# A change to a kernel

A Trainium2 kernel in raw Bass. Each change is traced through the code before it is run; then its result is given, and at the end why.

## The inputs

From the reference program:

~~~python
D_MODEL = 1024
BATCH = 1
SEQ = 1024
DEPTH = 2
DEC_BATCH = 8
DEC_SEQ = 8
PAST_LEN = 8192
PAGE_SIZE = 128
N_HEADS = 4
DQK = D_MODEL // (2 * N_HEADS)
DV = D_MODEL // N_HEADS
QK_WIDTH = N_HEADS * DQK
V_WIDTH = N_HEADS * DV
GATE_RANK = 16
GATE_TAU = 16.0
D_FF = -(-8 * D_MODEL // (3 * 256)) * 256
CHUNK = 64
EPS = 1e-6
FORGET_BIAS = 3.0
N_MLSTM = (DEPTH + 1) // 2
N_GLA = DEPTH // 2
MLSTM_IN = 2 * QK_WIDTH + 2 * V_WIDTH + 2 * N_HEADS
GLA_IN = 2 * QK_WIDTH + 2 * V_WIDTH + GATE_RANK
SPLIT_MAIN = [QK_WIDTH, 2 * QK_WIDTH, 2 * QK_WIDTH + V_WIDTH, 2 * QK_WIDTH + 2 * V_WIDTH]
kernel_name = "hybrid_mlstm_gla_decoder_step"
_drawn_inputs = setup_inputs
def setup_inputs(seed: int = 0) -> dict:
    key = jax.random.key(seed)
    ks = jax.random.split(key, 24)
    f32 = jnp.float32
    nrm = lambda k, shape, s: jax.random.normal(k, shape, f32) * s
    gain = lambda k, shape: 1.0 + nrm(k, shape, 0.05)
    return {
        "x_prompt": nrm(ks[0], (BATCH, SEQ, D_MODEL), 1.0),
        "x_sample": nrm(ks[1], (DEC_BATCH, DEC_SEQ, D_MODEL), 1.0),
        "state_mlstm_C": nrm(ks[2], (N_MLSTM, DEC_BATCH, N_HEADS, DQK, DV), 0.1),
        "state_mlstm_n": nrm(ks[3], (N_MLSTM, DEC_BATCH, N_HEADS, DQK), 0.5),
        "state_mlstm_m": nrm(ks[4], (N_MLSTM, DEC_BATCH, N_HEADS), 1.0),
        "state_gla_S": nrm(ks[5], (N_GLA, DEC_BATCH, N_HEADS, DQK, DV), 0.1),
        "g_pre_mix": gain(ks[6], (DEPTH, D_MODEL)),
        "g_post_mix": gain(ks[7], (DEPTH, D_MODEL)),
        "g_pre_ffn": gain(ks[8], (DEPTH, D_MODEL)),
        "g_post_ffn": gain(ks[9], (DEPTH, D_MODEL)),
        "w_in_mlstm": nrm(ks[10], (N_MLSTM, D_MODEL, MLSTM_IN), D_MODEL ** -0.5),
        "b_i_mlstm": nrm(ks[11], (N_MLSTM, N_HEADS), 0.1),
        "b_f_mlstm": FORGET_BIAS + nrm(ks[12], (N_MLSTM, N_HEADS), 0.5),
        "g_head_mlstm": gain(ks[13], (N_MLSTM, V_WIDTH)),
        "w_out_mlstm": nrm(ks[14], (N_MLSTM, V_WIDTH, D_MODEL), V_WIDTH ** -0.5),
        "w_in_gla": nrm(ks[15], (N_GLA, D_MODEL, GLA_IN), D_MODEL ** -0.5),
        "w_gate2_gla": nrm(ks[16], (N_GLA, GATE_RANK, QK_WIDTH), GATE_RANK ** -0.5),
        "b_gate_gla": nrm(ks[17], (N_GLA, QK_WIDTH), 0.1),
        "g_head_gla": gain(ks[18], (N_GLA, V_WIDTH)),
        "w_out_gla": nrm(ks[19], (N_GLA, V_WIDTH, D_MODEL), V_WIDTH ** -0.5),
        "w_ffn_gate": nrm(ks[20], (DEPTH, D_MODEL, D_FF), D_MODEL ** -0.5),
        "w_ffn_up": nrm(ks[21], (DEPTH, D_MODEL, D_FF), D_MODEL ** -0.5),
        "w_ffn_down": nrm(ks[22], (DEPTH, D_FF, D_MODEL), D_FF ** -0.5),
    }
def setup_inputs(seed=0):
    import zlib
    import numpy as np
    out = dict(_drawn_inputs(seed))
    spreads = {}
    factors = {}
    for name, (base, spread) in spreads.items():
        noise = np.random.default_rng([zlib.crc32(name.encode()), seed]).standard_normal(out[name].shape)
        drawn = base * np.exp(spread * noise) if base else spread * noise
        out[name] = __import__('jax').numpy.asarray(drawn.astype(out[name].dtype))
    for name, factor in factors.items():
        out[name] = (out[name] * factor).astype(out[name].dtype)
    return out
~~~

## The kernel

This version passes the check below. Parts that the changes do not touch are left out, as marked.

~~~python
from contextlib import ExitStack
import numpy as np
import concourse.bass as bass
from concourse import mybir
F32 = mybir.dt.float32
F32R = mybir.dt.float32r
U32 = mybir.dt.uint32
ALU = mybir.AluOpType
ACT = mybir.ActivationFunctionType
P = 128
D = 1024
KD = D // P
SEQ = 1024
NB, DS = 8, 8
TS = NB * DS
T = SEQ + TS
L = 128
NC = SEQ // L
H = 4
# ... lines 20 to 24 left out
QK_SCALE = float(P) ** -0.5
# ... lines 26 to 30 left out
NT = (512, 576)
# ... lines 32 to 40 left out
NPROJ = 25
NW = 3
class Unit:
    def __init__(self, kind, layer, blk, i, j=0):
# ... lines 45 to 50 stand in the diff
class Norm:
    def __init__(self, n, sub, blk, mixed):
        self.n, self.sub, self.blk, self.mixed = n, sub, blk, mixed
        self.post = None if sub < 0 else (V_POST_MIX if sub % 2 == 0 else V_POST_FFN) + KD * (sub // 2)
        self.pre = None if sub == 3 else (V_PRE_MIX if sub % 2 else V_PRE_FFN) + KD * ((sub + 1) // 2)
class Plan:
    def __init__(self):
        self.units = []
        self.at = {}
        self.norms = [Norm(n, *f) for n, f in enumerate((
            (-1, 0, 0), (-1, 1, 0), (0, 0, 4), (0, 1, 9), (1, 0, 9), (2, 0, 13), (1, 1, 13), (2, 1, 18), (3, 0, 18), (3, 1, 18)))]
# ... lines 62 to 83 left out
        self.at[u.kind, u.layer, u.blk, u.i, u.j] = len(self.units)
# ... lines 85 to 91 left out
    def ffn(self, layer, blk):
        U = lambda kind, i, j=0: Unit(kind, layer, blk, i, j)
        out = [U("G", 0), U("U", 0), U("G", 1), U("U", 1)]
        for b in range(PAIRS - 1):
            out += [U("G", 2 * b + 2), U("D", b, 0), U("D", b, 1), U("U", 2 * b + 2), U("G", 2 * b + 3), U("U", 2 * b + 3)]
        return out + [U("D", PAIRS - 1, 0), U("D", PAIRS - 1, 1)]
    def banks(self):
        at, n = 0, 0
# ... lines 100 to 106 stand in the diff
                mine = range(at, at + NG[u.blk])
                vacated = {}
                for b in mine:
                    if held[b]:
                        vacated[held[b][0]] = max(vacated.get(held[b][0], 0), held[b][1])
                counts[by] += 1
                u.groups.append(Group(n, at, vacated, counts[by]))
                for b in mine:
                    held[b] = (by, counts[by])
                at = (at + NG[u.blk]) % 4
                n += 1
    def tag(self, unit, *tag):
        self.units[unit].tags.append(tag)
def schedule(plan):
    at, units = plan.at, plan.units
# ... lines 122 to 126 left out
    def norm(sub, blk, u, posts=(), pres=()):
# ... lines 128 to 133 left out
        if pres:
            u = beside(u + 1)
            tag(u, "rstd", n, 1)
        for k0, k1 in pres:
            u = beside(u + 1)
            tag(u, "pre", n, k0, k1)
        return u
    ones = [(k, k + 1) for k in range(KD)]
# ... lines 142 to 147 stand in the diff
        u += 1
    tag(u, "rstd", 1, 1)
    for k0, k1 in twos:
        u += 1
        tag(u, "pre", 1, k0, k1)
# ... lines 153 to 241 left out
def order(plan):
    count = {"sum": 0, "rstd": 0, "post": 0, "pre": 0}
    N = plan.norms
    seen = []
    def take(what, n):
        count[what] += 1
        if n not in seen:
# ... lines 249 to 255 stand in the diff
            N[n].sum0 = take("sum", n)
        if u.kind == "D" and u.i == PAIRS - 1 and u.j == 0:
            n = plan.norm[2 * u.layer + 1, u.blk].n
            N[n].sum0 = take("sum", n)
        for t in u.tags:
            if t[0] == "sumx" and t[2] == 0:
                N[t[1]].sum1 = take("sum", t[1])
            if t[0] == "rstd":
# ... lines 264 to 273 left out
def wait(eng, sem, value):
    if value > 0:
        eng.wait_ge(sem, value)
# ... lines 277 to 279 left out
def memory(nc, ctx):
    g = Program()
    g.ps = ctx.enter_context(nc.psum_tensor("ps", [P, 8, 512], F32))
    def sb(name, shape, dt=F32):
        return ctx.enter_context(nc.sbuf_tensor(name, shape, dt))
    g.region = sb("region", [P, REGION // 4])
    base = nc.sbuf_base - REGION
    g.HH = [sb(f"HH{b}", [P, KD, NT[b]], F32R) for b in range(2)]
    g.HL = [sb(f"HL{b}", [P, KD, NT[b]], F32R) for b in range(2)]
    g.Y = [sb(f"Y{b}", [P, KD, NT[b]]) for b in range(2)]
# ... lines 290 to 294 left out
    g.E = sb("evicted", [P, 3, NT[1]])
# ... lines 296 to 298 left out
    g.avg = sb("avg", [P, P])
    g.vec = sb("vec", [P, NVEC])
    g.eps = sb("eps", [P, 1])
    g.mask = sb("mask", [P, L])
    g.mask8 = sb("mask8", [TS, TS])
    g.bmr = sb("batch_rows", [TS, NB])
    g.lmask = sb("level_masks", [P, NLV + 1, L], U32)
    g.reset = sb("reset", [P, L + TS])
    g.negi = sb("negi", [H, H])
    g.bi = sb("bias_if", [H, 2])
    g.W2 = sb("w_gate2", [16, H * P])
    g.NAT = sb("per_token", [P, NC + 1, 3 * H])
    g.DEC = sb("decay", [P, NC + NB, H])
    g.MP = sb("m_before", [H, NC + NB])
    g.DL = sb("declog", [H, NC + NB])
    g.DD = sb("decdiag", [H, NC + NB, H])
    g.NS = sb("n_columns", [P, (NB + 1) * H])
# ... lines 316 to 318 left out
    at = {"n": 0, "m": 0, "l": 0}
# ... lines 320 to 327 left out
    n.xs = piece("n", "xs", [P, KD, NT[1]])
    n.R = piece("n", "rstd", [P, NT[1]])
    n.acc = piece("n", "sum", [P, NT[1]])
# ... lines 331 to 349 left out
    x.KD = piece("l", "k_decayed", [P, H, L])
# ... lines 351 to 360 left out
    g.PT = nc.dram_tensor("proj_scratch", [28, P, T], F32, kind="Internal").ap()
    g.UW = nc.dram_tensor("row_scratch", [2, H, T], F32, kind="Internal").ap()
    g.XD = nc.dram_tensor("x_scratch", [KD, P, T], F32, kind="Internal").ap()
    return g
# ... lines 365 to 371 stand in the diff
    "masked", "decays", "q_ready", "k_ready", "scores", "k_copied", "v_copied", "num", "kv", "small", "sq_ready",
    "ln_ready", "est", "yn", "state_added", "y_turned", "y_gated", "y_hi", "y_lo",
    "args", "level_exp", "level_ready", "level_done", "merged", "eb", "kd_arg", "kd_exp", "kd_ready", "cleared",
# ... lines 375 to 381 stand in the diff
    for name, n in RINGS:
        s[name] = [nc.alloc_semaphore(f"{name}{j}") for j in range(n)]
    every = [x for v in s.values() for x in (v if isinstance(v, list) else [v])]
    ps = g.ps
# ... lines 386 to 388 left out
    def bank(b, blk):
        return ps[:, b:b + NG[blk], 0:GW[blk]]
    def toks(blk):
        return slice(T0[blk], T0[blk] + NT[blk])
# ... lines 393 to 408 left out
    before = None
    for u in units:
        u.hid0 = n_hid
        if u.kind in "PG":
            u.after_p = u.kind == "G" and before == "P"
            before = u.kind
# ... lines 415 to 418 left out
        if u.kind == "U":
# ... lines 420 to 423 left out
    for u in units:
        if u.kind == "P" and u.i >= 17:
            gained += 1
            u.gained = gained
# ... lines 428 to 434 stand in the diff
            if t[0] == "rstd":
                n += 1
    def rstds_by(layer, blk):
        first = CHUNKS[blk][0]
        name = "ma" if layer == 0 else "la"
        return next(v for (i, t), v in rstds_before.items() if t == (name, first) and units[i].layer == layer)
    SUM = lambda i, k: 8 * i + k
    with nc.Block() as block:
        @block.sync
        def _(sp):
            def load(n):
                u = units[n]
                wait(sp, s["w_lo"], n - NW + 1)
                sp.dma_start(g.wst[:, n % NW, :], weight(u)).then_inc(s["w_landed"][n % NW], 16)
# ... lines 449 to 455 stand in the diff
                    sp.wait_ge(s["x_stored"], 16 * (6 + KD))
                wait(sp, s["y_lo"], N.mixed)
                src = a["xT"] if N.sub <= 0 else g.XD
                sp.dma_start(g.n.xs[:, :, 0:NT[b]], src[:, :, toks(b)].rearrange("k p t -> p k t")
                             ).then_inc(s["xs_landed"], 16)
            def post(n, k0, k1):
                N = norms[n]
                b = N.blk
                if N.pre is None:
                    for k in range(k0, k1):
                        sp.wait_ge(s["x_added"], SUM(N.post0, k + 1))
                        sp.dma_start(a["yT"][k, :, toks(b)], g.n.xs[:, k, 0:NT[b]]).then_inc(
                            s["x_stored" if N.blk == 0 else "y_stored"], 16)
                elif k1 == KD:
                    sp.wait_ge(s["x_added"], SUM(N.post0, KD))
                    sp.dma_start(g.XD[:, :, toks(b)].rearrange("k p t -> p k t"), g.n.xs[:, :, 0:NT[b]]
                                 ).then_inc(s["x_stored"], 16)
            def evicted(u):
                if u.kind != "P" or u.i == 0:
                    return
# ... lines 476 to 482 stand in the diff
                for j in range(3):
                    sp.wait_ge(s["stored"][j], 16 * unit("P", layer, blk, i).stores[j])
            def rows(blk, j):
                if j != 2:
                    return
                Y = g.Y[blk]
                sp.wait_ge(s["gate_dve"], 13 * blk + 8)
                sp.dma_start(g.UW[0, :, toks(blk)], Y[0:H, 5, :]).then_inc(s["rows_stored"], 16)
                sp.wait_ge(s["gate_act"], 5 * blk + 4)
                sp.dma_start(g.UW[1, :, toks(blk)], Y[0:H, 2, :]).then_inc(s["rows_stored"], 16)
                if blk:
                    sp.dma_start(a["m_prompt"], Y[0:H, 4, 511:512]).then_inc(s["m_stored"], 16)
# ... lines 495 to 517 left out
            def region_free(layer, blk):
                n = {(0, 0): 1, (0, 1): 2, (1, 0): 4, (1, 1): 6}[layer, blk]
                sp.wait_ge(s["norm_lo"], SUM(norms[n].pre0, 8))
# ... lines 521 to 537 left out
            def lgate(blk, h):
                sp.wait_ge(s["b_cum"], 4 * blk + h + 1)
                sp.dma_start(g.PT[24 + h, :, toks(blk)], g.Y[blk][:, 3 + h, :]).then_inc(s["b_stored"], 16)
# ... lines 541 to 566 left out
            def c_load(layer, st):
                half, b = divmod(st, NB)
                if 4 * layer + st // 4:
                    sp.wait_ge(s["c_stored"][st % 4], 16 * (4 * layer + st // 4))
                src = C_in[layer].rearrange("l b h d v -> (l b) d h v")[b, :, 2 * half:2 * half + 2, :]
                CS = (g.x if layer else g.m).CS
                sp.dma_start(CS[:, st % 4, :, 0:DV], src).then_inc(s["c_landed"][st % 4], 16)
            def state_out(layer):
                sp.wait_ge(s["state_added"], NC * (layer + 1))
                dst = a["S_prompt" if layer else "C_prompt"].rearrange("l b h d v -> (l b d) h v")
                sp.dma_start(dst, g.C[:, :, 0:DV]).then_inc(s["outs"], 16)
# ... lines 578 to 589 left out
            def ss(layer, st):
                half, b = divmod(st, NB)
                sp.wait_ge(s["b_added"], 16 * layer + st + 1)
                dst = C_out[layer].rearrange("l b h d v -> (l b) d h v")[b, :, 2 * half:2 * half + 2, :]
                CS = (g.x if layer else g.m).CS
                sp.dma_start(dst, CS[:, st % 4, :, 0:DV]).then_inc(s["c_stored"][st % 4], 16)
                if st >= 1 and st + 3 < 16:
                    c_load(layer, st + 3)
            def sh(layer, half):
                if layer == 0 and half:
                    sp.wait_ge(s["n_saved"], 17)
                    sp.dma_start(a["n_out"], g.NS[:, :]).then_inc(s["outs"], 16)
# ... lines 602 to 623 stand in the diff
                    load(n + 3)
                evicted(u)
                for t in u.tags:
                    if t[0] in steps:
                        steps[t[0]](*t[1:])
            sp.wait_ge(s["y_stored"], 16 * KD)
            sp.wait_ge(s["x_stored"], 16 * (6 + KD))
            sp.wait_ge(s["outs"], 48)
# ... lines 632 to 638 stand in the diff
                whi, wlo = g.whi[:, n % NW, :], g.wlo[:, n % NW, :]
                W = GW[blk]
                for q, k in enumerate(ks):
                    if ready is not None:
                        pe.wait_ge(s["norm_lo"], ready + q + 1)
                    for m, (w, x) in enumerate(((wlo, hi), (whi, hi), (whi, lo))):
                        for t in range(NG[blk]):
                            mm = pe.matmul(ps[:, grp.bank + t, 0:W], wsl(w, k), x[:, k, t * W:(t + 1) * W],
                                           start=(q == 0 and m == 0), stop=(q == len(ks) - 1 and m == 2))
                mm.then_inc(s["groups"], 1)
            def free(grp):
                for by, count in grp.vacated.items():
                    pe.wait_ge(s["left_act" if by == "act" else "left_dve"], count)
            def dense(n, u):
                b = u.blk
                pe.wait_ge(s["w_lo"], n + 1)
                if u.kind == "D":
                    if u.j == 0:
                        pe.wait_ge(s["hid_lo_ready"], unit("U", u.layer, b, 2 * u.i + 1).hid)
# ... lines 658 to 670 left out
            def rstd(n, which):
                N = norms[n]
                i, r = (N.sum1, N.rstd1) if which else (N.sum0, N.rstd0)
                b = N.blk
                pe.wait_ge(s["summed"], SUM(i, 8))
                wait(pe, s["rstd_steps"], 5 * r)
                wait(pe, s["y_gated"], N.mixed)
                for t in range(NG[b]):
                    mm = pe.matmul(ps[:, M0 + t, 0:GW[b]], g.avg[:, :], g.n.acc[:, t * GW[b]:(t + 1) * GW[b]],
                                   start=True, stop=True)
                mm.then_inc(s["means"], 1)
            def mgates(blk, j):
                if j != 3:
                    return
                Y = g.Y[blk]
# ... lines 686 to 695 left out
            def ma(c):
                n = SIZE(c)
                if c in (0, 4):
                    pe.wait_ge(s["rstd_steps"], 5 * rstds_by(0, BLOCK(c)))
# ... lines 700 to 747 left out
            def lgate(blk, h):
                b = blk
                Y = g.Y[b]
                if h == 0:
                    pe.wait_ge(s["left_act"], unit("P", 1, b, 0).groups[0].ev)
# ... lines 753 to 759 left out
            def la(c):
                n = SIZE(c)
                if c in (0, 4):
                    pe.wait_ge(s["rstd_steps"], 5 * rstds_by(1, BLOCK(c)))
# ... lines 764 to 813 left out
            def ss(layer, st):
# ... lines 815 to 832 left out
                pe.wait_ge(s["c_landed"][st % 4], 16 * (4 * layer + st // 4 + 1))
# ... lines 834 to 836 left out
                for i in range(2):
                    mm = pe.matmul(ps[0:TS, M0 + i, 0:W], x.QB[:, st % 2, i, :], x.CS[:, st % 4, i, :],
                                   start=False, stop=(b == NB - 1))
                mm.then_inc(s["b_inter"], 1)
                pe.wait_ge(s["kb"], i0 + 1)
                wait(pe, s["b_added"], i0)
                for i in range(2):
                    mm = pe.matmul(ps[:, M0 + 2 + i, 0:W], x.KB[:, st % 2, i, :], x.V[0:TS, 2 * half + i, :],
                                   start=True, stop=True)
# ... lines 846 to 854 stand in the diff
                        steps[t[0]](*t[1:])
        @block.scalar
        def _(act):
            table = {"now": None}
            def exps():
                if table["now"] != "exp":
                    act.preload_act_table_set("natural_log_exp_and_others")
                    table["now"] = "exp"
            def hi(n):
                act.wait_ge(s["w_landed"][n % NW], 16 * (n // NW + 1))
                if n >= NW:
                    act.wait_ge(s["groups"], units[n - NW].groups[-1].n + 1)
                act.activation(g.whi[:, n % NW, :], g.wst[:, n % NW, :], ACT.Copy).then_inc(s["w_hi"], 1)
            def square(i, k, src, b):
                j = SUM(i, k)
                wait(act, s["summed"], j - 1)
                dst = g.n.sq[:, j % 2, 0:NT[b]]
                act.activation(grouped(dst, b) if src.shape != dst.shape else dst, src, ACT.Square
                               ).then_inc(s["squared"], 1)
            def evict(u):
# ... lines 875 to 880 stand in the diff
                                       ).then_inc(s["left_act"], 1)
                        return
                    wait(act, s["stored"][u.slot], 16 * u.before[u.slot])
                    wait(act, s["hid_lo_ready"], u.hid0)
                    func, scale = ACT.Copy, 1.0
                    if (u.layer == 0 and 5 <= u.i < 9) or (u.layer == 1 and 1 <= u.i < 5):
                        scale = QK_SCALE
                    if u.i >= 17:
                        func = ACT.Silu if u.layer else ACT.Sigmoid
                        table["now"] = "gate"
                    act.activation(grouped(g.E[:, u.slot, 0:NT[b]], b), bank(grp.bank, b), func, scale=scale
                                   ).then_inc(s["left_act"], 1)
                elif u.kind == "W":
                    grp = u.groups[0]
                    N = plan.norm[2 * u.layer, b]
                    act.wait_ge(s["groups"], grp.n + 1)
# ... lines 897 to 905 left out
                    act.activation(grouped(g.Y[b][:, u.i, :], b), bank(grp.bank, b), ACT.Copy).then_inc(s["left_act"], 1)
                elif u.kind == "G":
                    grp = u.groups[0]
                    c = u.i % 2
                    act.wait_ge(s["groups"], grp.n + 1)
                    if u.after_p:
                        for j in range(3):
                            act.wait_ge(s["stored"][j], 16 * u.stores[j])
                    if u.i < 2:
                        wait(act, s["hid_lo_ready"], u.hid0 - u.i)
                    else:
                        act.wait_ge(s["left_dve"], unit("U", u.layer, b, u.i - 2).groups[0].ev)
                    act.activation(grouped(g.E[:, c, 0:NT[b]], b), bank(grp.bank, b), ACT.Silu).then_inc(s["left_act"], 1)
                    table["now"] = "silu"
                elif u.kind == "U":
                    act.wait_ge(s["left_dve"], u.groups[0].ev)
                    act.activation(g.hh[:, u.i % 2, 0:NT[b]], g.E[:, 2, 0:NT[b]], ACT.Copy).then_inc(s["hid_hi_ready"], 1)
                elif u.i == PAIRS - 1:
                    N = plan.norm[2 * u.layer + 1, b]
                    for q in range(4):
                        act.wait_ge(s["left_dve"], u.groups[q].ev)
# ... lines 927 to 933 stand in the diff
                N = norms[n]
                r = N.rstd1 if which else N.rstd0
                b = N.blk
                exps()
                act.wait_ge(s["means"], r + 1)
                act.activation(grouped(g.n.acc[:, 0:NT[b]], b), bank(M0, b), ACT.Ln, bias=g.eps[:, 0:1]
                               ).then_inc(s["rstd_steps"], 1)
                act.wait_ge(s["rstd_steps"], 5 * r + 1)
                act.activation(g.n.R[:, 0:NT[b]], g.n.acc[:, 0:NT[b]], ACT.Exp, scale=-0.5).then_inc(s["rstd_steps"], 1)
            def post(n, k0, k1):
                N = norms[n]
                if N.pre is None:
                    return
                for k in range(k0, k1):
                    act.wait_ge(s["x_added"], SUM(N.post0, k + 1))
                    square(N.sum1, k, g.n.xs[:, k, 0:NT[N.blk]], N.blk)
            def pre(n, k0, k1):
# ... lines 951 to 957 stand in the diff
                d, e = 13 * blk, 5 * blk
                if j == 0:
                    exps()
                    act.wait_ge(s["gate_dve"], d + 3)
                    act.activation(Y[0:H, 3, :], Y[0:H, 2, :], ACT.Abs).then_inc(s["gate_act"], 1)
                    act.wait_ge(s["gate_act"], e + 1)
                    act.activation(Y[0:H, 3, :], Y[0:H, 3, :], ACT.Exp, scale=-1.0).then_inc(s["gate_act"], 1)
                    act.wait_ge(s["gate_act"], e + 2)
                    act.activation(Y[0:H, 3, :], Y[0:H, 3, :], ACT.Ln, bias=1.0).then_inc(s["gate_act"], 1)
                elif j == 2:
                    exps()
                    act.wait_ge(s["gate_dve"], d + 10)
                    act.activation(Y[0:H, 2, :], Y[0:H, 2, :], ACT.Exp).then_inc(s["gate_act"], 1)
# ... lines 971 to 1015 left out
            def rms(n, h0, h1, sq, ln, est, count):
# ... lines 1017 to 1020 left out
                act.activation(g.SM[0:n, 5, h0:h1], g.SM[0:n, 4, h0:h1], ACT.Exp, scale=-0.5).then_inc(est, 1)
            def y_high(c, layer):
                n, b = SIZE(c), BLOCK(c)
                TT = (g.x if layer else g.m).TT
                if c in (0, 4):
                    act.wait_ge(s["groups"], unit("P", layer, b, 24).groups[0].n + 1)
                act.wait_ge(s["y_gated"], 9 * layer + c + 1)
                act.activation(g.HH[b][:, :, AT(c):AT(c) + n], TT[:, :, 0:n], ACT.Copy).then_inc(s["y_hi"], 1)
            def me(c):
                y_high(c, 0)
            def lgate(blk, h):
                Y = g.Y[blk]
# ... lines 1033 to 1036 left out
                act.activation(grouped(Y[:, 1, :], blk), bank(M0 + 2, blk), ACT.Abs,
                               bias=g.vec[:, V_BGATE + h:V_BGATE + h + 1]).then_inc(s["z_abs"], 1)
                act.wait_ge(s["z_abs"], i + 1)
                act.activation(Y[:, 1, :], Y[:, 1, :], ACT.Exp, scale=-1.0).then_inc(s["z_log"], 1)
                act.wait_ge(s["z_log"], 2 * i + 1)
                act.activation(Y[:, 1, :], Y[:, 1, :], ACT.Ln, bias=1.0).then_inc(s["z_log"], 1)
# ... lines 1043 to 1050 left out
            def lx(c):
# ... lines 1052 to 1061 left out
                act.activation(x.QW[:, :, 0:n], B, ACT.Exp, scale=ITAU).then_inc(s["eb"], 1)
                act.wait_ge(s["kd_arg"], c + 1)
                act.activation(x.KD[:, :, 0:n], x.KD[:, :, 0:n], ACT.Exp, scale=ITAU).then_inc(s["kd_exp"], 1)
# ... lines 1065 to 1068 left out
            def la(c):
# ... lines 1070 to 1072 left out
                act.activation(x.KW[0:n, :, :], heads(2)[0:n], ACT.Copy).then_inc(s["k_copied"], 1)
# ... lines 1074 to 1087 left out
            def sh(layer, half):
# ... lines 1089 to 1096 left out
                for q in range(2):
                    h = 2 * half + q
                    scale = 1.0 if layer else g.SM[0:TS, 2, h:h + 1]
                    ins = act.activation(x.YN[0:TS, h, :], ps[0:TS, M0 + q, 0:DV], ACT.Square, scale=scale,
                                         accum_out=g.SM[0:TS, 3, h:h + 1])
                ins.then_inc(s["half_sq"], 1)
                rms(TS, 2 * half, 2 * half + 2, s["half_sq"], s["half_ln"], s["half_est"], i + 1)
# ... lines 1104 to 1121 stand in the diff
            def lo(n):
                dve.wait_ge(s["w_hi"], n + 1)
                dve.tensor_tensor(g.wlo[:, n % NW, :], g.wst[:, n % NW, :], g.whi[:, n % NW, :].bitcast(F32),
                                  ALU.subtract).then_inc(s["w_lo"], 1)
            def add_square(i, k, b):
                j = SUM(i, k)
                acc, sq = g.n.acc[:, 0:NT[b]], g.n.sq[:, j % 2, 0:NT[b]]
                dve.wait_ge(s["squared"], j + 1)
                if k == 0:
                    dve.tensor_copy(acc, sq).then_inc(s["summed"], 1)
                else:
                    dve.wait_ge(s["summed"], j)
# ... lines 1134 to 1141 stand in the diff
                elif u.kind == "W":
                    add_square(plan.norm[2 * u.layer, b].sum0, u.i, b)
                elif u.kind == "U":
                    grp = u.groups[0]
                    pr = g.E[:, 2, 0:NT[b]]
                    dve.wait_ge(s["groups"], grp.n + 1)
                    dve.wait_ge(s["left_act"], unit("G", u.layer, b, u.i).groups[0].ev)
                    wait(dve, s["hid_lo_ready"], u.hid - 1)
                    dve.tensor_tensor(grouped(pr, b), bank(grp.bank, b), grouped(g.E[:, u.i % 2, 0:NT[b]], b), ALU.mult
                                      ).then_inc(s["left_dve"], 1)
                    dve.wait_ge(s["hid_hi_ready"], u.hid)
                    dve.tensor_tensor(g.hl[:, u.i % 2, 0:NT[b]], pr, g.hh[:, u.i % 2, 0:NT[b]].bitcast(F32),
                                      ALU.subtract).then_inc(s["hid_lo_ready"], 1)
                elif u.kind == "D":
                    N = plan.norm[2 * u.layer + 1, b]
                    for q, grp in enumerate(u.groups):
# ... lines 1158 to 1160 left out
                        Y = grouped(g.Y[b][:, m, :], b)
                        dve.wait_ge(s["groups"], grp.n + 1)
                        if u.i == 0:
                            dve.tensor_copy(Y, bank(grp.bank, b)).then_inc(s["left_dve"], 1)
                        else:
                            dve.tensor_tensor(Y, bank(grp.bank, b), Y, ALU.add).then_inc(s["left_dve"], 1)
# ... lines 1167 to 1170 left out
            def sumx(n, k0, k1):
                for k in range(k0, k1):
                    add_square(norms[n].sum1, k, norms[n].blk)
            def rstd(n, which):
                N = norms[n]
                r = N.rstd1 if which else N.rstd0
                b = N.blk
                acc, R = g.n.acc[:, 0:NT[b]], g.n.R[:, 0:NT[b]]
                dve.wait_ge(s["rstd_steps"], 5 * r + 2)
                dve.scalar_tensor_tensor(acc, R, -0.5, R, ALU.mult, ALU.mult).then_inc(s["rstd_steps"], 1)
                dve.wait_ge(s["rstd_steps"], 5 * r + 3)
# ... lines 1182 to 1194 stand in the diff
                                             ).then_inc(s["scaled"], 1)
                    dve.wait_ge(s["scaled"], SUM(N.post0, k + 1))
                    dve.tensor_tensor(xs, xs, Y, ALU.add).then_inc(s["x_added"], 1)
                if N.pre is not None:
                    for k in range(k0, k1):
                        add_square(N.sum1, k, b)
            def pre(n, k0, k1):
                N = norms[n]
                b = N.blk
                R = g.n.R[:, 0:NT[b]]
                def low(k):
                    dve.wait_ge(s["norm_hi"], SUM(N.pre0, k + 1))
                    dve.tensor_tensor(g.HL[b][:, k, :], g.n.t[:, k % 2, 0:NT[b]], g.HH[b][:, k, :].bitcast(F32),
                                      ALU.subtract).then_inc(s["norm_lo"], 1)
                for k in range(k0, k1):
                    wait(dve, s["norm_lo"], SUM(N.pre0, k - 1))
                    dve.scalar_tensor_tensor(g.n.t[:, k % 2, 0:NT[b]], g.n.xs[:, k, 0:NT[b]],
                                             g.vec[:, N.pre + k:N.pre + k + 1], R, ALU.mult, ALU.mult
                                             ).then_inc(s["normed"], 1)
                    if k > k0:
                        low(k - 1)
                low(k1 - 1)
            def mgates(blk, j):
                Y = g.Y[blk]
# ... lines 1219 to 1227 left out
                    return row[:, 0:512].rearrange("p (c t) -> p c t", t=L)
                def by_batch(row):
                    return row[:, 512:576].rearrange("p (c t) -> p c t", t=DS)
                MPc = g.MP[:, c0:c0 + 4]
# ... lines 1232 to 1238 stand in the diff
                elif j == 1:
                    if blk == 0:
                        dve.memset(g.MP[:, 0:1], 0.0)
                    dve.wait_ge(s["gate_act"], 5 * blk + 3)
                    step(dve.scalar_tensor_tensor(Z, Z, 0.0, T1, ALU.min, ALU.subtract))
                    for q in range(4):
                        ins = dve.tensor_tensor_scan(T1[:, q * L:(q + 1) * L], g.reset[0:H, 0:L], Z[:, q * L:(q + 1) * L],
                                                     0.0, ALU.mult, ALU.add)
# ... lines 1247 to 1288 left out
            def ma(c):
# ... lines 1290 to 1299 left out
                dve.tensor_tensor(A, A, mask[:, :].unsqueeze(1).to_broadcast([n, H, n]), ALU.add).then_inc(s["masked"], 1)
                dve.wait_ge(s["wi_landed"], 16 * (c + 1))
                dve.wait_ge(s["qk_landed"], 16 * (c + 1))
                dve.tensor_tensor(m.QW[:, :, 0:n], m.QK[:, 0:H, 0:n], m.QW[:, :, 0:n], ALU.mult).then_inc(s["q_ready"], 1)
                dve.wait_ge(s["s_ready"], c + 1)
                dve.wait_ge(s["decays"], c + 1)
                dve.tensor_tensor(A, heads(3, n)[0:n], A, ALU.mult).then_inc(s["scores"], 1)
            def denominator(n, c, den, h0, h1, sem, base):
                SM = lambda r: g.SM[0:n, r, h0:h1]
                dve.tensor_copy(SM(0), den).then_inc(sem, 1)
                dve.wait_ge(sem, base + 1)
                dve.scalar_tensor_tensor(SM(1), SM(0), -1.0, SM(0), ALU.mult, ALU.max).then_inc(sem, 1)
# ... lines 1312 to 1315 left out
            def mb(c):
# ... lines 1317 to 1320 left out
                SM = lambda r: g.SM[:, r, :]
# ... lines 1322 to 1325 left out
            def scale_rows(n, h0, h1, sem, base):
                SM = lambda r: g.SM[0:n, r, h0:h1]
                dve.tensor_scalar(SM(6), SM(3), 1.0 / DV, EPS, ALU.mult, ALU.add)
                dve.tensor_tensor(SM(2), SM(2), SM(5), ALU.mult)
                dve.scalar_tensor_tensor(SM(7), SM(5), -0.5, SM(5), ALU.mult, ALU.mult).then_inc(sem, 1)
                dve.wait_ge(sem, base + 1)
                dve.tensor_tensor(SM(6), SM(7), SM(6), ALU.mult).then_inc(sem, 1)
                dve.wait_ge(sem, base + 2)
                dve.scalar_tensor_tensor(SM(7), SM(6), 1.5, SM(2), ALU.add, ALU.mult).then_inc(sem, 1)
# ... lines 1335 to 1341 left out
            def y_gate(c, layer):
# ... lines 1343 to 1350 left out
                dve.tensor_tensor(g.HL[b][:, :, AT(c):AT(c) + n], TT, g.HH[b][:, :, AT(c):AT(c) + n].bitcast(F32),
                                  ALU.subtract).then_inc(s["y_lo"], 1)
            def me(c):
                y_gate(c, 0)
            def lgate(blk, h):
                Y = g.Y[blk]
                i = 4 * blk + h
                dve.wait_ge(s["z_ready"], i + 1)
                dve.tensor_scalar(grouped(Y[:, 2, :], blk), bank(M0 + 2, blk), g.vec[:, V_BGATE + h:V_BGATE + h + 1], 0.0,
                                  ALU.add, ALU.min).then_inc(s["z_min"], 1)
                dve.wait_ge(s["z_log"], 2 * i + 2)
                dve.wait_ge(s["z_min"], i + 1)
                dve.tensor_tensor(Y[:, 2, :], Y[:, 2, :], Y[:, 1, :], ALU.subtract).then_inc(s["b_summed"], 1)
# ... lines 1364 to 1373 left out
            def level_args(c, v0, v1):
                x, n = g.x, SIZE(c)
                B = x.QK[:, 2 * H:3 * H, 0:n]
                for v in range(v0, v1):
# ... lines 1378 to 1384 left out
                    dve.tensor_tensor(halves(X, w, 1), halves(B, w, 1), mid, ALU.subtract).then_inc(s["args"], 1)
# ... lines 1386 to 1396 left out
            def lx(c):
# ... lines 1398 to 1416 left out
                dve.tensor_tensor(x.QW[:, :, 0:n], x.QW[:, :, 0:n], q, ALU.mult).then_inc(s["q_ready"], 1)
                dve.wait_ge(s["kd_exp"], c + 1)
                dve.tensor_tensor(x.KD[:, :, 0:n], x.KD[:, :, 0:n], k, ALU.mult).then_inc(s["kd_ready"], 1)
# ... lines 1420 to 1457 left out
            def gla_rows(n, h0, h1, sem, base):
                SM = lambda r: g.SM[0:n, r, h0:h1]
                dve.tensor_scalar(SM(6), SM(3), 1.0 / DV, EPS, ALU.mult, ALU.add)
                dve.scalar_tensor_tensor(SM(7), SM(5), -0.5, SM(5), ALU.mult, ALU.mult).then_inc(sem, 1)
                dve.wait_ge(sem, base + 1)
                dve.tensor_tensor(SM(6), SM(7), SM(6), ALU.mult).then_inc(sem, 1)
                dve.wait_ge(sem, base + 2)
                dve.scalar_tensor_tensor(SM(7), SM(6), 1.5, SM(5), ALU.add, ALU.mult).then_inc(sem, 1)
# ... lines 1466 to 1468 left out
            def prepare(layer, st):
# ... lines 1470 to 1476 left out
                if not layer:
                    wait(dve, s["b_inter"], i0 - 3)
                    col = b * H + 2 * half
                    dve.tensor_copy(x.CS[:, st % 4, :, DV:DV + 1], g.NS[:, col:col + 2].unsqueeze(2)).then_inc(s["n_ready"], 1)
# ... lines 1481 to 1492 left out
            def ss(layer, st):
# ... lines 1494 to 1509 left out
                if not layer:
                    dve.wait_ge(s["b_added"], i0 + 1)
                    col = b * H + 2 * half
                    dve.tensor_copy(g.NS[:, col:col + 2].unsqueeze(2), x.CS[:, st % 4, :, DV:DV + 1]).then_inc(s["n_saved"], 1)
            def sh(layer, half):
# ... lines 1515 to 1519 left out
                else:
# ... lines 1521 to 1525 left out
                    if half:
                        dve.wait_ge(s["state_added"], NC)
                        dve.tensor_copy(g.NS[:, NB * H:].unsqueeze(2), g.C[:, :, DV:DV + 1]).then_inc(s["n_saved"], 1)
                for q in range(2):
                    ins = dve.tensor_scalar(x.YN[0:TS, h0 + q, :], ps[0:TS, M0 + q, 0:DV], g.SM[0:TS, 7, h0 + q:h0 + q + 1],
                                            None, ALU.mult)
                ins.then_inc(s["half_yn"], 1)
# ... lines 1533 to 1550 stand in the diff
OUTS = [("yT", (KD, P, T)), ("C_prompt", (1, 1, 4, 128, 256)), ("n_out", (P, (NB + 1) * H)), ("m_prompt", (H, 1)),
        ("S_prompt", (1, 1, 4, 128, 256)), ("C_sample", (1, 8, 4, 128, 256)), ("m_sample", (H, NB)),
        ("S_sample", (1, 8, 4, 128, 256))]
def constants():
# ... lines 1555 to 1559 left out
    after = np.where(s <= l, 0.0, NEG).astype(f)
# ... lines 1561 to 1571 left out
def layout(v):
# ... lines 1573 to 1580 left out
        for at, part in extra:
# ... lines 1582 to 1590 left out
    vec = np.concatenate([np.asarray(v[n]).reshape(-1, P) for n in (
# ... lines 1592 to 1625 left out
~~~

## The check

Each version is built for the chip and then run in the instruction-level simulator with its race detector on. The run must end, and the outputs must be finite and agree with the reference within bounds. A version can fail by a data race, a semaphore race, a deadlock, NaN or inf, wrong values, a read of memory that it has not written, or a refusal by the build. The simulator fills memory that was never written with NaN and refuses most reads of bytes that still belong to an earlier tile.

## Change 1, to the kernel above

~~~diff
--- before.py
+++ after.py
@@ -45,6 +45,7 @@
         self.kind, self.layer, self.blk, self.i, self.j = kind, layer, blk, i, j
         self.groups = []
         self.tags = []
+        self.late = kind == "P" and layer == 0 and blk == 0
 class Group:
     def __init__(self, n, bank, vacated, ev):
         self.n, self.bank, self.vacated, self.ev = n, bank, vacated, ev
@@ -100,7 +101,7 @@
         counts = {"act": 0, "dve": 0}
         held = [None] * 4
         for u in self.units:
-            by = "dve" if u.kind in "UD" else "act"
+            by = "dve" if u.kind in "UD" or u.late else "act"
             for _ in range(4 if u.kind == "D" else 1):
                 if u.blk and at % 2:
                     at = (at + 1) % 4
@@ -142,6 +143,7 @@
     twos = [(k, k + 2) for k in range(0, KD, 2)]
     fours = [(0, 4), (4, 8)]
     mgates = ("mg1", "mg2", "mg3", "mg4")
+    tag(at["P", 0, 0, 1, 0], "rstd", 0, 1)
     u = at["P", 0, 0, 3, 0]
     for k0, k1 in twos:
         tag(u, "sumx", 1, k0, k1)
@@ -249,7 +251,7 @@
             seen.append(n)
         assert seen[-1] == n and n == len(seen) - 1, (what, n, seen)
         return count[what] - 1
-    N[0].sum1, N[0].rstd1, N[0].pre0 = take("sum", 0), take("rstd", 0), take("pre", 0)
+    N[0].sum1, N[0].pre0 = take("sum", 0), take("pre", 0)
     for u in plan.units:
         if u.kind == "W" and u.i == 0:
             n = plan.norm[2 * u.layer, u.blk].n
@@ -365,7 +367,7 @@
 SEMS = (
     "w_hi", "w_lo", "groups", "left_act", "left_dve", "gained", "hid_hi_ready", "hid_lo_ready",
     "consts", "xs_landed", "x_stored", "squared", "summed", "means", "rstd_steps", "scaled", "x_added", "normed",
-    "norm_hi", "norm_lo",
+    "norm_hi", "norm_lo", "consts_first", "scaled_late", "opened",
     "gate_dve", "gate_act", "nat_turned", "nat_copied", "rows_stored", "m_stored", "z_ready", "z_min", "z_abs",
     "z_log", "b_summed", "b_cum", "b_stored",
     "qk_landed", "vt_landed", "u_landed", "wi_landed", "o_landed", "zeroed", "s_zeroed", "s_ready", "k_turned", "v_turned",
@@ -375,7 +377,7 @@
     "n_ready", "qb_zeroed", "qb", "kb", "b_inter", "b_state", "b_added", "n_saved", "half_yn", "half_sq", "half_ln", "half_est",
     "half_small", "outs", "y_stored",
 )
-RINGS = (("w_landed", NW), ("stored", 3), ("c_landed", 4), ("c_stored", 4))
+RINGS = (("w_landed", NW), ("x_landed", KD), ("stored", 3), ("c_landed", 4), ("c_stored", 4))
 def program(nc, g, plan, a):
     units, norms = plan.units, plan.norms
     s = {name: nc.alloc_semaphore(name) for name in SEMS}
@@ -428,7 +430,7 @@
     def unit(kind, layer, blk, i, j=0):
         return units[plan.at[kind, layer, blk, i, j]]
     rstds_before = {}
-    n = 1
+    n = 0
     for i, u in enumerate(units):
         for t in u.tags:
             rstds_before[i, t] = n
@@ -449,7 +451,9 @@
             def xload(n):
                 N = norms[n]
                 b = N.blk
-                if n and norms[n - 1].pre is not None:
+                if n == 1:
+                    sp.wait_ge(s["summed"], SUM(norms[0].sum1, KD))
+                if norms[n - 1].pre is not None:
                     sp.wait_ge(s["norm_lo"], SUM(norms[n - 1].pre0, 8))
                     wait(sp, s["x_stored"], 16 * max(0, n - 2))
                 if n == 9:
@@ -476,7 +480,7 @@
                 if u.i >= 17:
                     sp.wait_ge(s["gained"], u.gained)
                 else:
-                    sp.wait_ge(s["left_act"], u.groups[0].ev)
+                    sp.wait_ge(s["left_dve" if u.late else "left_act"], u.groups[0].ev)
                 sp.dma_start(g.PT[u.i - 1, :, toks(u.blk)], g.E[:, u.slot, 0:NT[u.blk]]
                              ).then_inc(s["stored"][u.slot], 16)
             def landed(layer, blk, i):
@@ -602,22 +606,20 @@
             steps = {"xload": xload, "post": post, "mload": mload, "mb": mb, "md": md, "lg": lgate, "lload": lload,
                      "lb": lb, "ma": ma, "l2": l2, "ss": ss, "sh": sh, "mg3": rows}
             load(0)
-            xload(0)
-            sp.dma_start(g.avg[:, :], a["c_avg"]).then_inc(s["consts"], 16)
-            sp.dma_start(g.eps[:, :], a["c_eps"]).then_inc(s["consts"], 16)
-            sp.dma_start(g.vec[:, :], a["vectors"]).then_inc(s["consts"], 16)
+            sp.dma_start(g.vec[:, :], a["vectors"]).then_inc(s["consts_first"], 16)
+            for k in range(KD):
+                sp.dma_start(g.n.xs[:, k, 0:NT[0]], a["xT"][k, :, toks(0)]).then_inc(s["x_landed"][k], 16)
             load(1)
+            sp.dma_start(g.avg[:, :], a["c_avg"]).then_inc(s["consts_first"], 16)
+            sp.dma_start(g.eps[:, :], a["c_eps"]).then_inc(s["consts_first"], 16)
+            load(2)
             for ap, src in ((g.ident, "c_ident"), (g.ones, "c_ones"), (g.mask, "c_causal"), (g.mask8, "c_causal8"),
-                            (g.bmr, "c_batch_rows"), (g.lmask, "c_levels"), (g.reset, "c_reset"), (g.negi, "c_negi"),
-                            (g.bi, "bias_if"), (g.W2, "w_gate2"), (g.NS, "n_in"), (g.MP, "m_in")):
-                dst = ap[:, 0:NB * H] if src == "n_in" else ap[:, NC:NC + NB] if src == "m_in" else ap
-                if src == "c_levels":
-                    sp.dma_start(g.lmask[:, :, :], a[src]).then_inc(s["consts"], 16)
-                elif src in ("n_in", "m_in"):
-                    sp.dma_start(dst, a[src]).then_inc(s["consts"], 16)
-                else:
-                    sp.dma_start(ap[:, :], a[src]).then_inc(s["consts"], 16)
-            load(2)
+                            (g.bmr, "c_batch_rows"), (g.reset, "c_reset"), (g.negi, "c_negi"), (g.bi, "bias_if"),
+                            (g.W2, "w_gate2")):
+                sp.dma_start(ap[:, :], a[src]).then_inc(s["consts"], 16)
+            sp.dma_start(g.lmask[:, :, :], a["c_levels"]).then_inc(s["consts"], 16)
+            sp.dma_start(g.NS[:, 0:NB * H], a["n_in"]).then_inc(s["consts"], 16)
+            sp.dma_start(g.MP[:, NC:NC + NB], a["m_in"]).then_inc(s["consts"], 16)
             xload(1)
             for n, u in enumerate(units):
                 if n + 3 < len(units):
@@ -632,7 +634,7 @@
             sp.wait_ge(s["m_stored"], 32)
             for j in range(4):
                 sp.wait_ge(s["c_stored"][j], 16 * 8)
-        CONSTS = 15
+        CONSTS = 12
         @block.tensor
         def _(pe):
             def products(hi, lo, n, wsl, ks, grp, blk, ready=None):
@@ -846,9 +848,10 @@
                 mm.then_inc(s["b_state"], 1)
             steps = {"rstd": rstd, "mg4": mgates, "ma": ma, "mb": mb, "md": md, "me": me, "lg": lgate, "la": la,
                      "l1": l1, "l2": l2, "lb": lb, "le": le, "ss": ss}
-            pe.wait_ge(s["consts"], 16 * CONSTS)
-            rstd(0, 1)
+            pe.wait_ge(s["consts_first"], 48)
             for n, u in enumerate(units):
+                if n == 4:
+                    pe.wait_ge(s["consts"], 16 * CONSTS)
                 dense(n, u)
                 for t in u.tags:
                     if t[0] in steps:
@@ -875,6 +878,13 @@
                 b = u.blk
                 if u.kind == "P":
                     grp = u.groups[0]
+                    if u.late:
+                        if u.i >= 17:
+                            E = g.E[:, u.slot, 0:NT[b]]
+                            act.wait_ge(s["left_dve"], grp.ev)
+                            act.activation(E, E, ACT.Sigmoid).then_inc(s["opened"], 1)
+                            table["now"] = "gate"
+                        return
                     act.wait_ge(s["groups"], grp.n + 1)
                     if u.i == 0:
                         act.activation(grouped(g.Y[b][:, 0, :], b), bank(grp.bank, b), ACT.Copy
@@ -927,7 +937,7 @@
                         square(N.sum0, 4 * u.j + q, g.Y[b][:, 4 * u.j + q, :], b)
             def sumx(n, k0, k1):
                 N = norms[n]
-                act.wait_ge(s["xs_landed"], 16 * (n + 1))
+                act.wait_ge(s["xs_landed"], 16 * n)
                 for k in range(k0, k1):
                     square(N.sum1, k, g.n.xs[:, k, 0:NT[N.blk]], N.blk)
             def rstd(n, which):
@@ -951,7 +961,7 @@
                 N = norms[n]
                 b = N.blk
                 for k in range(k0, k1):
-                    act.wait_ge(s["normed"], SUM(N.pre0, k + 1))
+                    act.wait_ge(s["normed"], SUM(N.pre0 - 1, k + 1))
                     act.activation(g.HH[b][:, k, :], g.n.t[:, k % 2, 0:NT[b]], ACT.Copy).then_inc(s["norm_hi"], 1)
             def mgates(blk, j):
                 Y = g.Y[blk]
@@ -1104,18 +1114,25 @@
             steps = {"sumx": sumx, "rstd": rstd, "post": post, "pre": pre, "mg1": mgates, "mg3": mgates, "mg4": mgates,
                      "ma": ma, "mb": mb, "me": me, "lg": lgate, "lx": lx, "la": la, "l1": l1, "lb": lb, "le": le,
                      "sh": sh}
-            act.wait_ge(s["consts"], 16 * CONSTS)
             hi(0)
-            sumx(0, 0, KD)
+            act.wait_ge(s["consts_first"], 48)
+            for k in range(KD):
+                act.wait_ge(s["x_landed"][k], 16)
+                x = g.n.xs[:, k, 0:NT[0]]
+                act.activation(g.HH[0][:, k, :], x, ACT.Copy, scale=g.vec[:, norms[0].pre + k:norms[0].pre + k + 1]
+                               ).then_inc(s["norm_hi"], 1)
+                square(norms[0].sum1, k, x, 0)
             hi(1)
-            rstd(0, 1)
-            pre(0, 0, KD)
             for n, u in enumerate(units):
+                if n == 4:
+                    act.wait_ge(s["consts"], 16 * CONSTS)
                 if n + 2 < len(units):
                     hi(n + 2)
+                if n == 0:
+                    rstd(0, 1)
                 evict(u)
                 for t in u.tags:
-                    if t[0] in steps:
+                    if t[0] in steps and t[:2] != ("rstd", 0):
                         steps[t[0]](*t[1:])
         @block.vector
         def _(dve):
@@ -1134,8 +1151,23 @@
                     dve.tensor_tensor(acc, acc, sq, ALU.add).then_inc(s["summed"], 1)
             def evict(n, u):
                 b = u.blk
+                if u.late:
+                    grp, R0 = u.groups[0], g.Y[0][:, 6, :]
+                    dve.wait_ge(s["groups"], grp.n + 1)
+                    if u.i == 0:
+                        dve.wait_ge(s["rstd_steps"], 5)
+                        dve.tensor_tensor(g.Y[0][:, 0, :], ps[:, grp.bank, :], R0, ALU.mult).then_inc(s["left_dve"], 1)
+                        return
+                    wait(dve, s["stored"][u.slot], 16 * u.before[u.slot])
+                    E = g.E[:, u.slot, 0:NT[0]]
+                    scale = QK_SCALE if 5 <= u.i < 9 else 1.0
+                    dve.scalar_tensor_tensor(E, ps[:, grp.bank, :], scale, R0, ALU.mult, ALU.mult
+                                             ).then_inc(s["left_dve"], 1)
                 if u.kind == "P" and u.i >= 17:
-                    dve.wait_ge(s["left_act"], u.groups[0].ev)
+                    if u.late:
+                        dve.wait_ge(s["opened"], u.i - 16)
+                    else:
+                        dve.wait_ge(s["left_act"], u.groups[0].ev)
                     E = g.E[:, u.slot, 0:NT[b]]
                     j = V_HEAD[u.layer] + u.i - 17
                     dve.tensor_scalar(E, E, g.vec[:, j:j + 1], None, ALU.mult).then_inc(s["gained"], 1)
@@ -1182,13 +1214,14 @@
                 dve.scalar_tensor_tensor(grouped(acc, b), bank(M0, b), EPS, grouped(acc, b), ALU.add, ALU.mult
                                          ).then_inc(s["rstd_steps"], 1)
                 dve.wait_ge(s["rstd_steps"], 5 * r + 4)
-                dve.scalar_tensor_tensor(R, acc, 1.5, R, ALU.add, ALU.mult).then_inc(s["rstd_steps"], 1)
+                out = R if n else g.Y[0][:, 6, :]
+                dve.scalar_tensor_tensor(out, acc, 1.5, R, ALU.add, ALU.mult).then_inc(s["rstd_steps"], 1)
                 dve.wait_ge(s["rstd_steps"], 5 * r + 5)
             def post(n, k0, k1):
                 N = norms[n]
                 b = N.blk
                 R = g.n.R[:, 0:NT[b]]
-                dve.wait_ge(s["xs_landed"], 16 * (n + 1))
+                dve.wait_ge(s["xs_landed"], 16 * n)
                 for k in range(k0, k1):
                     Y, xs = g.Y[b][:, k, :], g.n.xs[:, k, 0:NT[b]]
                     dve.scalar_tensor_tensor(Y, Y, g.vec[:, N.post + k:N.post + k + 1], R, ALU.mult, ALU.mult
@@ -1232,7 +1265,7 @@
                 MPb = g.MP[:, NC:NC + NB]
                 last_c, last_b = slice(L - 1, 512, L), slice(512 + DS - 1, 576, DS)
                 if j == 0:
-                    dve.wait_ge(s["left_act"], unit("P", 0, blk, 0).groups[0].ev)
+                    dve.wait_ge(s["left_act" if blk else "left_dve"], unit("P", 0, blk, 0).groups[0].ev)
                     step(dve.tensor_scalar(I, GP, g.bi[:, 0:1], None, ALU.add))
                     step(dve.tensor_copy(Z, Y[32:32 + H, 0, :]))
                     step(dve.tensor_scalar(Z, Z, g.bi[:, 1:2], None, ALU.add))
@@ -1533,18 +1566,25 @@
             steps = {"sumx": sumx, "rstd": rstd, "post": post, "pre": pre, "mg1": mgates, "mg2": mgates, "mg3": mgates,
                      "mg4": mgates, "ma": ma, "mb": mb, "md": md, "me": me, "lg": lgate, "lx": lx, "l1": l1, "l2": l2,
                      "lb": lb, "le": le, "ss": ss, "sh": sh}
-            dve.wait_ge(s["consts"], 16 * CONSTS)
             lo(0)
-            sumx(0, 0, KD)
+            dve.wait_ge(s["consts_first"], 48)
+            for k in range(KD):
+                dve.wait_ge(s["norm_hi"], k + 1)
+                j = norms[0].pre + k
+                dve.scalar_tensor_tensor(g.HL[0][:, k, :], g.n.xs[:, k, 0:NT[0]], g.vec[:, j:j + 1],
+                                         g.HH[0][:, k, :].bitcast(F32), ALU.mult, ALU.subtract).then_inc(s["norm_lo"], 1)
+                add_square(norms[0].sum1, k, 0)
             lo(1)
-            rstd(0, 1)
-            pre(0, 0, KD)
             for n, u in enumerate(units):
+                if n == 4:
+                    dve.wait_ge(s["consts"], 16 * CONSTS)
                 if u.kind != "D" and n + 2 < len(units):
                     lo(n + 2)
+                if n == 0:
+                    rstd(0, 1)
                 evict(n, u)
                 for t in u.tags:
-                    if t[0] in steps:
+                    if t[0] in steps and t[:2] != ("rstd", 0):
                         steps[t[0]](*t[1:])
     nc.clear_and_free_semaphores(every)
     nc.all_engine_barrier()
~~~

### Trace

1. Hunks in order.
 - `Unit` gets `late` for layer 0, block 0 projections.
 - `banks` counts late units under "dve".
 - `schedule` tags P(0,0,1) with `("rstd", 0, 1)`; `order` drops the fixed `rstd1`; `rstds_before` starts at 0.
 - `SEMS` gains `consts_first`, `scaled_late`, `opened`; `RINGS` gains eight `x_landed`.
 - `xload`: extra wait for n = 1. `evicted`: late units wait on `left_dve`.
 - SP prologue: x of norm 0 in eight DMAs, constants split 3 + 12, `CONSTS` = 12.
 - PE: waits `consts_first`, loses `rstd(0, 1)`, waits `consts` at n = 4.
 - ACT: late eviction only applies Sigmoid on `g.E`; thresholds for `xs_landed` and `normed` shift; the prologue writes `HH[0]` as x·gain.
 - DVE: late eviction multiplies by `g.Y[0][:, 6, :]`; the rstd of norm 0 lands there; the `mgates` wait changes; the prologue writes `HL[0]`.

2. Arithmetic. `HH[0]` takes `ACT.Copy` of x with scale `g.vec[:, pre+k]`, and `HL[0]` takes x·gain − HH. The per-token rstd is a factor along the free dimension, so it commutes with the projection. It is applied by `scalar_tensor_tensor(E, ps, scale, R0, mult, mult)`. The scale range `5 <= u.i < 9` matches the old layer 0 branch. Gate biases are added later, in `mgates`, after the multiply. Sigmoid follows the multiply and the head gain follows Sigmoid. The value is unchanged up to rounding.

3. Operand legality. The Trainium skill says an ACTIVATE takes scale as an immediate or a [128,1] per-partition pointer; the kernel already passes such a pointer to Square. DVE reads one PSUM tensor, plus `R0` in SBUF, and both start at partition 0. Block 0 has 512 fp32 columns, which is one bank, so `ps[:, grp.bank, :]`, `E` and `R0` are all [128, 512].

4. Constants. First group: vec, avg, eps, so 48. Second: ident, ones, mask, mask8, bmr, reset, negi, bi, W2 make 9; lmask, NS and MP bring 12, matching `CONSTS = 12`. Early readers: vec in the ACT and DVE prologues, avg on PE, eps in ACT `rstd`; each engine first waits `consts_first` ≥ 48. Is any of the twelve read before unit 4? The printed early tags are rstd 0 at unit 1 and sumx 1 from unit 3, and neither reads them. The placement of `mg1`, which reads `g.bi`, is left out.

5. Prologue by hand. SP issues load(0), vec, eight x pieces, load(1), avg, eps, load(2) and the constants, then blocks in `xload(1)`. ACT k=0: `x_landed[0]` ≥ 16, `norm_hi` = 1, square with no wait, `squared` = 1. DVE k=0: `norm_hi` ≥ 1, HL, `norm_lo` = 1, `squared` ≥ 1, acc copied, `summed` = 1. ACT k=2 rewrites sq slot 0 after `summed` ≥ 1. ACT k=7 waits `summed` ≥ 6. The end values are 8 everywhere. Nothing there needs SP after its issued DMAs, so no cycle arises.

6. Does `xload(1)` overwrite xs too early? Readers are ACT Copy, ACT Square and DVE HL. `summed` ≥ 8 follows every square; `norm_lo` ≥ 8 follows every HL, each of which waited on its `norm_hi`. Both waits are present, so the load is ordered. `sp.wait_ge(s["summed"], SUM(norms[0].sum1, KD))` closes it.

7. Shifted counts. Norm 0 no longer increments `xs_landed`, so norm n is the n-th load and needs 16·n; both `sumx` and `post` use that. `normed` begins with norm 1, whose `pre0` is 1: ACT waits `SUM(0, k+1)`, so 1..8. `norm_hi` and `norm_lo` still count norm 0, so their thresholds stay. The `t` ring for norm 1, k=0 waits `norm_lo` ≥ 7, already met; `t` had no earlier user.

8. Can `rstd(0)` deadlock? ACT and DVE run it at n = 0, while PE runs it after unit 1's products. PE dense(1) needs `w_lo` ≥ 2 from `lo(1)`, issued before the loop. ACT `hi(2)` and DVE `lo(2)` precede `rstd(0)`, and `hi(2)` has no groups wait. Assuming units 0 and 1 are P(0,0,0) and P(0,0,1), both groups use fresh banks with nothing vacated. PE reaches `means` = 1, ACT gives steps 1 and 2, DVE steps 3 to 5. The `t[:2] != ("rstd", 0)` test prevents a second run at unit 1.

9. `order`: sum and pre of norm 0 are taken first, then rstd 0 from unit 1; sumx 1 begins at unit 3, so the `seen` assertion holds and rstd 0 gets index 0. `rstds_before` starts at 0 and gains one at that tag, so later values equal the former ones.

10. Is rstd 0 protected from norm 1? acc is rewritten by DVE's `add_square` for norm 1 at unit 3, after DVE waited `rstd_steps` ≥ 5. PE `rstd(1)` waits 5·1 before reusing M0. ACT writes `n.R` after that. Late units read `Y[0]` row 6 rather than `n.R`, so the later reuse of the region cannot disturb them.

11. `Y[0]` row 6. The printed gate code of block 0 uses rows 0, 2, 3, 4 and 5; its remaining row names are left out. Layer 1 `lgate` uses rows to 6, and W units write all rows; both come after layer 0's block 0 projections. Could ACT's W copy into row 6 pass a late DVE read? For i = 24 ACT itself waited `left_dve` at that unit before Sigmoid, and DVE's earlier reads precede that count. Closed.

12. PSUM hand-off. Late groups record ("dve", count) in `held`; DVE increments `left_dve` once per late unit, including the early return at i = 0. ACT's late path never increments `left_act`. `free` waits on the matching semaphore per vacated bank, and `lo` and `hi` are unaffected.

13. `g.E` ring. DVE waits `stored[slot]` ≥ 16·before, then writes; for i < 17 SP waits `left_dve` and stores. For i = 17: DVE writes, ACT waits `left_dve`, Sigmoid increments `opened` = 1, DVE waits `u.i - 16` = 1, multiplies by the gain, and SP waits `gained`. For i = 24, `opened` ≥ 8. That assumes ascending i; the unit list is left out. ACT waits for DVE's multiply and DVE then waits for ACT's Sigmoid of the same unit, without a cycle, because `hi(n+2)` precedes ACT's eviction and serves DVE's `lo(n+2)`.

14. Stalls moved to DVE. DVE at unit n may wait for the store three units back; SP issued that store before its tags of that unit. The former ACT wait blocked ACT's next `hi`, hence DVE's `lo` one unit later, so the printed chain likely gains no new cycle. Block 1 projections stay on ACT and wait `stored`.

15. Remaining waits on `left_act` for block 0: `mgates` j=0 now uses `left_dve` when `blk` is 0, and `evicted` selects by `late`. PE `lgate` names layer 1, which is not late. `exps()` is called in `rstd(0)` before Ln, and Sigmoid sets `table["now"]` to "gate". `scaled_late` is unused and harmless.

16. Weighing. No printed line yields a fault. The riskiest new access is row 6 of `Y[0]` as a long-lived rstd; it is written before `rstd_steps` ≥ 5, waited on by DVE, and its later overwrite is closed by `act.wait_ge(s["left_dve"], grp.ev)`. Remaining doubt lies in left-out tag positions and gate row names. The forecast is a pass.

Verdict before the run: it passes the check (chance of passing: 86 in 100).

### Result

The version passed the check. It also gave the right result on a Trainium2 chip.

## Why change 1 passed

A near version deadlocked:

~~~text
DeadlockException: Deadlock detected!
simulate(): machine quiescent with 10 timeline(s) still parked — deadlock:
  Core 0: PE waits for ACT, ACT waits for PE.
  Core 0: PE is stuck at I-2162 (EventSemaphore, just before kernel.py:707): rstd_steps (Sem114) is 10 and must be >= 15. ACT I-18997 (Activation, kernel.py:949) would add 1, but comes 195 instructions after I-18719, where ACT is stuck; 69 more instructions would add to it.
  Core 0: ACT is stuck at I-18719 (Activation, kernel.py:1007): k_turned (Sem144) is 0 and must be >= 1. PE I-2171 (Matmult, kernel.py:711) would add 1, but comes 9 instructions after I-2162, where PE is stuck; 17 more instructions would add to it.
[cut]
~~~

From that version to this one:

~~~diff
--- before.py
+++ after.py
@@ -431,5 +431,5 @@
         return units[plan.at[kind, layer, blk, i, j]]
     rstds_before = {}
-    n = 1
+    n = 0
     for i, u in enumerate(units):
         for t in u.tags:
~~~

Moving norm 0's rstd from the prologue to a tag on unit P(0,0,1) could most easily have broken the table `rstds_before`. It counts rstds seen in the units' tags, and PE's `ma` uses it: `pe.wait_ge(s["rstd_steps"], 5 * rstds_by(0, BLOCK(c)))`. Formerly norm 0's rstd had no tag, so the count started at 1. Now `tag(at["P", 0, 0, 1, 0], "rstd", 0, 1)` is counted by the loop, so the start must be `n = 0`.

The near version kept `n = 1` and counted norm 0 twice. Its message agrees: PE waits for `rstd_steps` >= 15, which is three rstds, while the value is 10, two rstds (norms 0 and 1, likely at the first `ma`). The next rstd's ACT instruction comes 195 instructions after I-18719, where ACT waits for `k_turned`; PE's I-2171, which would raise it, comes 9 instructions after the stuck I-2162. Hence the cycle.

With `n = 0` the wait is 10, already met. The rule, that a wait must not demand an increment its own progress gates, is shown by the message; the count comes from the code. The pre-change kernel was protected by its untagged prologue rstd with `n = 1`.

The trace in hindsight. Step 9 decided it: "starts at 0 and gains one at that tag, so later values equal the former ones". Recounted, the value after norm 1 is 2, giving a wait of 10.

Step 11 is false in "uses rows 0, 2, 3, 4 and 5": the only printed gate access to row 4 stands under `if blk`, so the printed rows for block 0 are 0, 2, 3 and 5.

Steps 4, 8, 11 and 13 rested on left-out lines (tag places, unit order, gate row names), and step 14's store ordering was partly a guess. The passing simulator and chip runs settle those doubts for this version. Step 16 ranked row 6 as riskiest; the near run broke at the count instead.

To carry over. When work moves from a prologue into a tagged schedule, recompute every table that counts those tags, including its starting value, and check each wait threshold built from it against the increments that can precede it.
